# A change to a kernel

A Trainium2 kernel in raw Bass. Each change is traced through the code before it is run; then its result is given, and at the end why.

## The inputs

From the reference program:

~~~python
D_MODEL = 1024
BATCH = 1
SEQ = 512
DEPTH = 1
CTX_LEN = 256
GRID_W = 64
A_HEADS = 4
A_DK = 128
A_DV = 128
A_KW = A_HEADS * A_DK
A_VW = A_HEADS * A_DV
A_CHUNK = 64
B_WIDTH = 512
HYENA_ORDER = 2
HYENA_SHORT = 3
HYENA_EMB = 33
HYENA_BANDS = (HYENA_EMB - 1) // 2
HYENA_FFN = 64
HYENA_FAST_DECAY = 0.3
HYENA_SLOW_DECAY = 1.5
HYENA_TARGET = 1e-2
HYENA_SHIFT = 0.05
HYENA_L1_EPS = 1e-6
D_FF = 2816
N_MOD = 9
RMS_EPS = 1e-6
COL_V = 0
COL_FFW = COL_V + A_VW
COL_FBW = COL_FFW + A_KW
COL_Q = COL_FBW + A_KW
COL_G = COL_Q + A_KW
COL_HY = COL_G + A_VW
COL_MERGE = COL_HY + 3 * B_WIDTH
IN_COLS = COL_MERGE + 2 * D_MODEL
DEPTH_2 = 2
D_MIX = D_MODEL
HEAD_DIM = 64
CONV_CH = D_MIX // 4
CONV_K = 3
ATT_HEADS = D_MIX // 2 // HEAD_DIM
ATT_KV_HEADS = 2
ATT_GROUP = ATT_HEADS // ATT_KV_HEADS
WINDOW = 128
BLOCK = 128
GLA_HEADS = D_MIX // 4 // HEAD_DIM
GLA_DK = HEAD_DIM
GLA_DV = HEAD_DIM
GLA_RANK = 16
GLA_NORMALIZER = 16.0
GLA_CHUNK = 32
N_MOD_2 = 6
ROPE_BASE = 10000.0
def setup_inputs(seed=0):
    out = dict(first_inputs(seed))
    for name, value in second_inputs(seed + 1).items():
        if name != "x":
            out[name + "_2"] = value
    return out
def setup_inputs(seed=0):
    import zlib
    import numpy as np
    out = dict(_drawn_inputs(seed))
    spreads = {}
    factors = {'ctx': 8.0,
     'c_ctx': 8.0,
     'mod_b': 2.809,
     'hgrn_lb_logits': 8.0,
     'hyena_conv_b': 6.863,
     'hyena_freq1': 5.181,
     'hyena_freq2': 7.065,
     'b_mod_2': 2.707,
     'norm1_g_2': 3.669,
     'norm2_g_2': 18.112,
     'attn_sink_2': 64.0,
     'gla_gate_b_2': 5.022,
     'gla_norm_g_2': 37.866,
     'final_norm_g_2': 21.373}
    for name, (base, spread) in spreads.items():
        noise = np.random.default_rng([zlib.crc32(name.encode()), seed]).standard_normal(out[name].shape)
        drawn = base * np.exp(spread * noise) if base else spread * noise
        out[name] = __import__('jax').numpy.asarray(drawn.astype(out[name].dtype))
    for name, factor in factors.items():
        out[name] = (out[name] * factor).astype(out[name].dtype)
    return out
~~~

## The kernel

This version passes the check below. Parts that the changes do not touch are left out, as marked.

~~~python
from contextlib import ExitStack
from contextlib import contextmanager
import numpy as np
import concourse.bass as bass
from concourse import mybir
ALU = mybir.AluOpType
ACT = mybir.ActivationFunctionType
AX = mybir.AxisListType
F32 = mybir.dt.float32
F32R = mybir.dt.float32r
U8 = mybir.dt.uint8
I32 = mybir.dt.int32
P = 128
D = 1024
KC = D // P
NX = 512
NCTX = 256
NT = NX + NCTX
CH = P
XCH = NX // CH
ALLCH = NT // CH
F_THIRDS = (8, 8, 6)
DFF = sum(F_THIRDS) * P
EPS = 1e-6
# ... lines 25 to 28 left out
HD = 64
# ... lines 30 to 35 left out
VEC_AT = {}
# ... lines 37 to 41 left out
class Tally:
# ... lines 43 to 45 left out
    def now(self, name, more=0, share=1):
        base = self.n.get(name, 0) // share + more
        per = self.per.get(name, 0) // share
        return self.i * per + base if self.i is not None and per else base
    def passed(self, name, count=1):
        self.n[name] = self.n.get(name, 0) + count
    def next(self, name, count=1):
        self.passed(name, count)
        return self.now(name)
    @contextmanager
    def turns(self, i, turns, **per):
        before = dict(self.n)
# ... lines 58 to 65 left out
    def take(self, kind):
        self.passed(kind)
        return (self.n[kind] - 1) % 2
    def place(self, kind, back=0):
        return (self.n.get(kind, 0) - back) % 2
    def free(self, kind, back=0):
        return self.read(kind, back, 1)
    def read(self, kind, back=1, more=2):
        base = (self.n.get(kind, 0) - back) // 2 + more
        per = self.per.get(kind, 0) // 2
        return self.i * per + base if self.i is not None and per else base
def memory_map():
# ... lines 78 to 81 left out
        at[name] = top
        top += (words + 7) // 8 * 8
# ... lines 84 to 90 stand in the diff
        put(name, words)
    at["arena"] = top
    return at
def build(nc, ins, out, stop=None):
# ... lines 95 to 97 left out
    with ExitStack() as ctx:
# ... lines 99 to 101 left out
        def fixed(name, shape, dt=F32, parts=P):
            return at(name, shape, A[name], dt, parts)
        def arena(name, shape, words, dt=F32, parts=P):
            n = int(np.prod(shape)) if dt != U8 else int(np.prod(shape)) // 4
            assert words + n <= arena_words, (name, words, n, arena_words)
            return at(name, shape, A["arena"] + words, dt, parts)
        ident, ones, blk, rot = (fixed(n, [P]) for n in ("ident", "ones", "blk", "rot"))
        reset = fixed("reset", [NT])
        masks = fixed("masks", [2, 8, P], U8)
        amask = fixed("amask", [3 * P])
        vecs = fixed("vecs", [NVEC])
        mods = fixed("mods", [72, 2])
        cs = fixed("cs", [KC, 2])
        c4 = fixed("c4", [KC, 4], F32R)
        scv = fixed("scv", [KC, 2])
        hgv = fixed("hgv", [KC, 2])
        lb = fixed("lb", [4, 8])
# ... lines 119 to 124 stand in the diff
        wr_lo = fixed("wr_lo", [RING, D], F32R)
        H = fixed("H", [KC, NT])
        xx = (fixed("xx_hi", [KC, NX], F32R), fixed("xx_lo", [KC, NX], F32R))
        xc = (fixed("xc_hi", [KC, NCTX], F32R), fixed("xc_lo", [KC, NCTX], F32R))
# ... lines 129 to 132 left out
        xt = arena("xt", [2, NT], 16 * NT)
        rstd = arena("rstd", [NT], 18 * NT)
        sq = arena("sq", [2, NT], 16384)
        ssq = arena("ssq", [NT], 16384 + 2 * NT)
# ... lines 137 to 152 left out
        oab = (arena("oab_hi", [8, NX], 0, F32R), arena("oab_lo", [8, NX], 4096, F32R))
# ... lines 154 to 156 left out
        hu = at("hu", [4, P], A["lrs"])
# ... lines 158 to 160 left out
        def unit_space(tag, w, toks, nsub):
            r = {}
            for name, shape in (("lf", [NT]), ("cum", [NT]), ("eq", [NT]), ("ek", [NT]), ("ktok", [NT]),
# ... lines 164 to 173 left out
        vt1 = arena("vt1", [2, NT], 0)
        vtok1 = arena("vtok1", [ALLCH, 512], 8192)
# ... lines 176 to 182 stand in the diff
        mo = (arena("mo_hi", [8, NT], 0, F32R), arena("mo_lo", [8, NT], 8 * NT, F32R))
        u2, end2 = unit_space("u2", 0, NT, 2)
# ... lines 185 to 188 left out
        vtok2 = arena("vtok2", [ALLCH, 256], 12288)
        oacc2 = arena("oacc2", [2, NT], 13824)
        gg = arena("gg", [2, NT], 15360)
# ... lines 192 to 198 stand in the diff
        aq = arena("aq", [4, NT], 12288)
        akx = arena("akx", [NT], 12288 + 4 * NT)
        avt = arena("avt", [ALLCH, P], 12288 + 5 * NT)
# ... lines 202 to 210 left out
        def mslot(s):
            return ps[:, 2 + s, :]
        kdram = nc.dram_tensor("hyena_k", [18, P, 512], F32, kind="Internal").ap()
        n_tiles = ins["stream"].shape[0] if stop in (None, 9) else max(4, 4 + sum((72, 68, 64, 116, 28, 116, 28, 68, 0)[:stop]))
        def vec(name, i=0, n=1):
            a, _ = VEC_AT[name]
            return vecs[:, a + i:a + i + n]
        def semaphore(name):
            return ctx.enter_context(nc.semaphore(name))
# ... lines 220 to 222 left out
        misc_done = semaphore("misc_done")
        dve_step = semaphore("dve_step")
        act_step = semaphore("act_step")
# ... lines 226 to 233 left out
        root_ready = semaphore("root_ready")
# ... lines 235 to 248 left out
        decay_in = semaphore("decay_in")
        decay_ready = semaphore("decay_ready")
        ke_ready = semaphore("ke_ready")
        ex_in = semaphore("ex_in")
# ... lines 253 to 260 stand in the diff
        k_landed = semaphore("k_landed")
# ... lines 262 to 287 left out
        final_ready = semaphore("final_ready")
# ... lines 289 to 292 left out
        misc_free = [semaphore(f"misc_free{s}") for s in range(2)]
# ... lines 294 to 296 left out
        def pe_tile(pe, tally, groups, order=None):
# ... lines 298 to 340 left out
        def pe_x_tiles(pe, tally, count, with_ctx, order=None):
# ... lines 342 to 355 left out
        def act_proj(act, tally, dst, n, func=ACT.Copy, done=None):
# ... lines 357 to 369 left out
        def skip_tiles(tally, tiles, groups=None):
# ... lines 371 to 387 left out
        def pe_mod_columns(pe, tally, row, back=1):
# ... lines 389 to 397 left out
        def act_mod_input(act, tally, cname):
# ... lines 399 to 402 left out
            act.activation(c4[:, :, 0:4:2], cs[:, :, :], ACT.Copy).then_inc(c_hi, 1)
            act.wait_ge(c_hi, tally.next("c_hi"))
        def act_mod_tiles(act, tally, count):
            for _ in range(count):
                tally.passed("tile_used")
                split_tile(act, tally)
        def dve_mod_input(dve, tally):
            dve.wait_ge(c_hi, tally.next("c_hi"))
            dve.tensor_tensor(c4[:, :, 1:4:2], cs[:, :, :], c4[:, :, 0:4:2], ALU.subtract).then_inc(c_ready, 1)
# ... lines 412 to 417 left out
        def dve_mod_columns(dve, tally, bias, m):
            ms = tally.take("misc_done")
            dve.wait_ge(misc_done, tally.now("misc_done"))
            dve.tensor_tensor(mods[:, bass.ds(m, 4), :], mslot(ms)[:, 0:8].rearrange("p (j v) -> p j v", v=2),
# ... lines 422 to 427 stand in the diff
            act.activation(sq[:, place:place + 1, 0:n], H[:, bass.ds(m, 1), 0:n], ACT.Square).then_inc(sq_ready, 1)
            act.wait_ge(sq_ready, tally.next("sq_ready"))
        def dve_sum_start(dve, tally):
            for half in range(2):
                dve.memset(ssq[:, half * NT // 2:(half + 1) * NT // 2], 0.0).then_inc(ssq_step, 1)
                dve.wait_ge(ssq_step, tally.next("ssq_step"))
        def dve_sum(dve, tally, place, n):
# ... lines 435 to 441 stand in the diff
                act.wait_ge(slot_free[tally.place("group", 2)], tally.read("group", 2))
                for m in range(KC):
                    act.wait_ge(ssq_step, tally.next("ssq_step"))
# ... lines 445 to 475 stand in the diff
                dve.tensor_scalar(scv[:, :, :], mods[:, 8 * scale:8 * scale + 8, :], 1.0, None, ALU.add
                    ).then_inc(dve_step, 1)
                dve.wait_ge(dve_step, tally.next("dve_step"))
                if gain is not None:
                    dve.tensor_tensor(scv[:, :, :], scv[:, :, :],
                                              gain.unsqueeze(2).broadcast_to([P, KC, 2]), ALU.mult
                                                  ).then_inc(dve_step, 1)
                    dve.wait_ge(dve_step, tally.next("dve_step"))
            if not summed:
# ... lines 485 to 526 stand in the diff
            if with_mod:
                pe.wait_ge(c_ready, tally.now("c_ready"))
# ... lines 529 to 552 left out
        def act_ffn(act, tally, with_ctx, with_mod=False, last=False):
# ... lines 554 to 595 left out
        def dve_ffn(dve, tally, with_ctx, gate, factor, mod_bias=None):
# ... lines 597 to 642 left out
        def dve_residual(dve, tally, slot, m, with_ctx):
            for v, (a, b) in enumerate(((0, NX), (NX, NT))[:2 if with_ctx else 1]):
                ins = dve.scalar_tensor_tensor(out=H[:, bass.ds(m, 1), a:b], in0=gslot(slot)[:, a:b].unsqueeze(1),
# ... lines 646 to 651 left out
        def chunks(ap):
            return ap.rearrange("p (c t) -> p c t", t=CH)
        def unit(space, u, per_direction):
            two = (space["eq"], space["lf"]), (space["ek"], space["ktok"])
            U = dict(space)
# ... lines 657 to 730 left out
        def act_decays(act, tally, U, scale):
            end = 0 if U["bw"] else CH - 1
# ... lines 733 to 745 left out
        def act_unit_head(act, tally, U, toks, scale):
# ... lines 747 to 750 left out
            act.activation(U["ktok"][:, :], mslot(ms)[:, 0:NT], ACT.Copy).then_inc(misc_free[ms], 1)
# ... lines 752 to 760 left out
        def dve_cum(dve, tally, U):
            bw = U["bw"]
            cum, lf = U["cum"][:, :], U["lf"][:, :]
# ... lines 764 to 783 stand in the diff
            cum = halves(U["cum"][:, 0:toks], b)
            n = toks // (2 * b)
            a = cum[:, :, 1, 0:1] if U["bw"] else cum[:, :, 0, b - 1:b]
            a = a.broadcast_to([P, n, b])
            first, second = cum[:, :, 0, :], cum[:, :, 1, :]
            if U["bw"]:
                upper, lower = (first, a), (a, second)
            else:
                upper, lower = (a, first), (second, a)
            dve.tensor_tensor(x[:, :, 0, :], *upper, ALU.subtract).then_inc(ex_in, 1)
            dve.tensor_tensor(x[:, :, 1, :], *lower, ALU.subtract).then_inc(ex_in, 1)
            tally.passed("ex_in", 2)
        def dve_unit_head(dve, tally, U, q, k, toks):
            dve_seam(dve, tally, U, 0, toks)
            dve.wait_ge(decay_ready, tally.next("decay_ready"))
            dve.tensor_tensor(U["ek"][:, :], U["ek"][:, :], k[:, :], ALU.mult).then_inc(ke_ready, 1)
# ... lines 800 to 802 left out
        def dve_unit(dve, tally, U, q, k, nsub, toks, oacc, ahead, head):
# ... lines 804 to 827 left out
                dve.tensor_tensor(chunks(U["P"][:, j, 0:toks]), chunks(mslot(ms)[:, 0:toks]),
                                            ident[:, :].unsqueeze(1).broadcast_to([P, nch, CH]), ALU.mult
                                                ).then_inc(misc_free[ms], 1)
# ... lines 831 to 835 left out
            add = mslot(ms)
            for n_, c in enumerate(order[:5]):
# ... lines 838 to 845 left out
                else:
                    ins = dve.scalar_tensor_tensor(out=dst, in0=U["S"][:, n_, :], scalar=U["dec"][:, c:c + 1], in1=src,
# ... lines 848 to 868 left out
            if not bw:
                ins = dve.tensor_copy(oacc, mslot(ms)[:, 0:toks])
            else:
# ... lines 872 to 920 stand in the diff
            pe.wait_ge(misc_free[place], tally.free("misc_done"))
# ... lines 922 to 929 left out
            pe.wait_ge(misc_free[place], tally.free("misc_done"))
# ... lines 931 to 1021 left out
        def dve_filters(dve, tally):
# ... lines 1023 to 1046 left out
            bias = VEC_AT["mod_b"][0]
# ... lines 1048 to 1091 left out
        def pe_values(pe, tally, count, vt, order=None):
# ... lines 1093 to 1121 left out
        def pe_hgrn(pe, tally):
# ... lines 1123 to 1128 left out
            for u in range(8):
# ... lines 1130 to 1133 left out
                def head(nxt=u + 1):
                    return pe_unit_head(pe, tally, unit(u1, nxt, 4)) if nxt < 8 else None
# ... lines 1136 to 1142 stand in the diff
            act.wait_ge(tile_used, tally.now("tile_used"))
            act.activation(unit(u1, u, 4)["lf"][:, :], gslot(slot)[:, 0:NT], ACT.Sigmoid
# ... lines 1145 to 1147 left out
        def act_log_forget(act, tally, u):
            lf = unit(u1, u, 4)["lf"][:, :]
            act.wait_ge(f_ready, tally.next("f_ready"))
            act.activation(lf, lf, ACT.Ln).then_inc(lf_ready, 1)
            act.wait_ge(lf_ready, tally.next("lf_ready"))
        def act_hgrn(act, tally):
# ... lines 1154 to 1158 left out
            act.activation(lb[:, 0:2, :], lb[:, 0:2, :], ACT.Exp).then_inc(lb_exp, 1)
# ... lines 1160 to 1172 left out
            act.wait_ge(misc_free[tally.place("misc_done", 1)], tally.read("misc_done"))
            act.dma_start(dft[:, :, :], ins["dft"]).then_inc(dft_landed, 16)
# ... lines 1175 to 1181 stand in the diff
            dve.wait_ge(slot_free[tally.place("group", 1)], tally.read("group"))
            dve.tensor_scalar(f, f, lb[:, 3, u:u + 1], lb[:, 2, u:u + 1], ALU.mult, ALU.add).then_inc(dve_step, 1)
            dve.wait_ge(dve_step, tally.next("dve_step"))
            dve.tensor_scalar(k1[u % 2][:, :], f, -1.0, 1.0, ALU.mult, ALU.add).then_inc(f_ready, 1)
            dve.wait_ge(f_ready, tally.next("f_ready"))
        def dve_hgrn(dve, tally):
            a = vec("lbl", 0, 8)
            b = vec("lbl", 8, 8)
            dve.tensor_tensor(lb[:, 2, :], a, b, ALU.max).then_inc(dve_step, 1)
            dve.wait_ge(dve_step, tally.next("dve_step"))
            dve.tensor_tensor(lb[:, 0, :], a, lb[:, 2, :], ALU.subtract).then_inc(dve_step, 1)
            dve.wait_ge(dve_step, tally.next("dve_step"))
            dve.tensor_tensor(lb[:, 1, :], b, lb[:, 2, :], ALU.subtract).then_inc(lb_in, 1)
# ... lines 1195 to 1201 left out
            dve.tensor_tensor(lb[:, 1, :], lb[:, 0, :], lb[:, 1, :], ALU.add).then_inc(dve_step, 1)
            dve.wait_ge(dve_step, tally.next("dve_step"))
            dve.reciprocal(lb[:, 1, :], lb[:, 1, :]).then_inc(dve_step, 1)
            dve.wait_ge(dve_step, tally.next("dve_step"))
            dve.tensor_tensor(lb[:, 2, :], lb[:, 0, :], lb[:, 1, :], ALU.mult).then_inc(dve_step, 1)
            dve.wait_ge(dve_step, tally.next("dve_step"))
            dve.tensor_scalar(lb[:, 3, :], lb[:, 2, :], -1.0, 1.0, ALU.mult, ALU.add).then_inc(dve_step, 1)
# ... lines 1209 to 1214 left out
            for u in range(8):
# ... lines 1216 to 1222 left out
                    dve_unit_head(dve, tally, unit(u1, nxt, 4), q1[:, nxt % 4, :], k1[nxt % 2], NX)
                dve_unit(dve, tally, unit(u1, u, 4), q1[:, u % 4, :], k1[u % 2][:, :], 1, NX, oacc1[:, u % 4, :],
# ... lines 1225 to 1231 stand in the diff
            for g in range(4):
                for o in range(2):
                    pe.wait_ge(hv_ready, tally.next("hv_ready"))
                    place = tally.place("misc_done")
                    pe.wait_ge(misc_free[place], tally.free("misc_done"))
                    m = mslot(place)
                    for t in range(4):
                        last = pe.transpose(m[:, t * P:(t + 1) * P], hv[:, 0, t * P:(t + 1) * P], ident[:, :])
# ... lines 1240 to 1243 left out
                    pe.wait_ge(misc_free[place], tally.free("misc_done"))
# ... lines 1245 to 1281 left out
        def dve_hyena(dve, tally):
            dve.memset(hp[:, :, 0:514:513], 0.0).then_inc(edge_ready, 1)
            dve.wait_ge(edge_ready, 1)
            for g in range(4):
                skip_tiles(tally, 3)
                dve.wait_ge(slot_free[tally.place("group", 1)], tally.read("group"))
                for j in range(3):
# ... lines 1289 to 1292 left out
                    for tap in (1, 2):
                        ins = dve.scalar_tensor_tensor(out=hv[:, j, :], in0=hp[:, j, tap:tap + NX],
# ... lines 1295 to 1427 left out
        def pe_gla(pe, tally, toks):
# ... lines 1429 to 1432 left out
            pe.wait_ge(misc_free[place], tally.free("misc_done"))
            m = mslot(place)
            for k in range(KC):
                for pi, (w, part) in enumerate(((0, 0), (0, 1), (1, 0))):
                    for rhs, col, n in x_spans(k, True):
                        last = pe.matmul(m[0:32, col:col + n], lrs[w][:, k, :], rhs[part],
# ... lines 1439 to 1447 left out
            for u in range(4):
# ... lines 1449 to 1452 left out
                def head(nxt=u + 1):
# ... lines 1454 to 1460 stand in the diff
            act.dma_start(gatew[:, :, :], ins["gatew"][layer]).then_inc(gate_landed, 16)
            act.dma_start(lrw[:, :, :], ins["lrw"][layer]).then_inc(lrw_landed, 16)
            act.wait_ge(lrw_landed, 16 * (layer + 1))
            act.activation(lrs[0][:, :, :], lrw[:, :, :], ACT.Copy).then_inc(lrw_hi, 1)
# ... lines 1465 to 1467 left out
            for t in range(2):
# ... lines 1469 to 1471 left out
                act.activation(gq[:, t, :], gslot(slot)[:, 0:NT], ACT.Copy, scale=HD ** -0.5
# ... lines 1473 to 1477 left out
            for t in range(2):
                act_proj(act, tally, gg[:, t, 0:toks], toks, ACT.Silu)
            def soft(u, place, count):
                U = unit(u2, u, 2)
                x = U["ek"][:, :]
                act.wait_ge(misc_free[place], count)
                act.activation(x, U["lf"][:, :], ACT.Abs).then_inc(act_step, 1)
# ... lines 1485 to 1487 left out
                act.activation(x, x, ACT.Ln, bias=1.0).then_inc(ge_ready, 1)
# ... lines 1489 to 1491 left out
            for u in range(4):
                gate = []
                def ahead(li, nxt=u + 1):
# ... lines 1495 to 1497 left out
                        soft(nxt, *gate)
# ... lines 1499 to 1505 stand in the diff
            dve.wait_ge(lrw_hi, tally.next("lrw_hi"))
            dve.tensor_tensor(lrs[1][:, :, :], lrw[:, :, :], lrs[0][:, :, :], ALU.subtract).then_inc(lrw_ready, 1)
# ... lines 1508 to 1513 left out
            dve.tensor_copy(small[:, 0:1], vec("final_w")).then_inc(lr_ready, 1)
# ... lines 1515 to 1519 left out
            def gate(u):
                ms = tally.take("misc_done")
                dve.wait_ge(misc_done, tally.now("misc_done"))
                dve.tensor_scalar(unit(u2, u, 2)["lf"][:, :], mslot(ms)[:, 0:NT], vec("gate_b", 4 * layer + u), None,
                                  ALU.add).then_inc(misc_free[ms], 1)
                dve.wait_ge(misc_free[ms], tally.read("misc_done"))
            def log_gate(u):
                U = unit(u2, u, 2)
                dve.wait_ge(ge_ready, tally.next("ge_ready"))
                dve.scalar_tensor_tensor(out=U["lf"][:, :], in0=U["lf"][:, :], scalar=0.0, in1=U["ek"][:, :],
                                         op0=ALU.min, op1=ALU.subtract).then_inc(dve_step, 1)
# ... lines 1531 to 1536 left out
            for u in range(4):
# ... lines 1538 to 1543 left out
                        dve_cum(dve, tally, unit(u2, nxt, 2))
                def head(nxt=u + 1):
# ... lines 1546 to 1552 stand in the diff
                    act_proj(act, tally, cv[:, j, t, 0:toks], toks)
            for t in range(2):
                act.wait_ge(conv_ready, tally.next("conv_ready"))
                act.activation(mo[0][:, t, 0:toks], cy[:, 0:toks], ACT.Copy).then_inc(ohi_ready, 1)
                act.wait_ge(ohi_ready, tally.next("ohi_ready"))
        def dve_conv2(dve, tally, layer, toks):
# ... lines 1559 to 1564 left out
            for t in range(2):
                for a, b, sh in parts:
                    ins = dve.tensor_tensor(cu[:, a + sh:b + sh], cv[:, 0, t, a:b], cv[:, 1, t, a:b], ALU.mult)
                    ins.then_inc(dve_step, 1)
                    dve.wait_ge(dve_step, tally.next("dve_step"))
                for a, b, sh in parts:
                    w = 6 * layer
                    dve.tensor_scalar(cy[:, a:b], cu[:, a + sh - 1:b + sh - 1], vec("conv2_w", w + t), None,
                                              ALU.mult).then_inc(dve_step, 1)
                    dve.wait_ge(dve_step, tally.next("dve_step"))
                    for tap in (1, 2):
                        dve.scalar_tensor_tensor(out=cy[:, a:b], in0=cu[:, a + sh - 1 + tap:b + sh - 1 + tap],
                                                         scalar=vec("conv2_w", w + 2 * tap + t), in1=cy[:, a:b],
                                                         op0=ALU.mult, op1=ALU.add).then_inc(dve_step, 1)
# ... lines 1579 to 1668 left out
        def act_attention(act, tally, layer, toks):
# ... lines 1670 to 1685 left out
            def expo(i):
# ... lines 1687 to 1697 left out
                if lk:
                    act.activation(pr[:, i % 2, NCTX:NCTX + lk * P], sl[:, i % 2, 0:lk * P], ACT.Exp,
                                              bias=neg, scale=ATT_SCALE, accum_out=sums[:, 0:1]).then_inc(act_step, 1)
# ... lines 1701 to 1721 left out
        def dve_attention(dve, tally, layer, toks):
            skip_tiles(tally, 1)
            dve.wait_ge(rope_landed, 16 * (layer + 1))
            def rotate(dst, src, n):
# ... lines 1726 to 1733 left out
                ins = dve.tensor_tensor(dst[:, 0:NX], dst[:, 0:NX], arot[:, 0:NX], ALU.add)
# ... lines 1735 to 1828 left out
        first = [(vecs[:, :], ins["vecs"]), (fz[:, :], ins["fz"]), (fw1[:, :], ins["fw1"]), (fw2[:, :], ins["fw2"]),
# ... lines 1830 to 1864 left out
        def _(pe):
            tally = Tally()
            pe.wait_ge(first_landed, 16 * len(first))
            for stage in stages:
# ... lines 1869 to 1894 left out
                elif stage == "final":
                    pe_norm(pe, tally, False)
        @block.scalar
        def _(act):
            tally = Tally()
            act.wait_ge(first_landed, 16 * len(first))
            for s in range(RING):
                act.wait_ge(landed[s], 16)
                act.activation(wr_hi[:, s, :], raw[:, s, :], ACT.Copy).then_inc(tile_hi, 1)
                act.wait_ge(tile_hi, tally.next("tile_hi"))
            for stage in stages:
                if stage == "filters":
                    act_filters(act, tally)
                elif stage == "block1_ffn1":
# ... lines 1909 to 1921 stand in the diff
                elif stage[:-1] == "block2_mix":
                    toks = NT if stage[-1] == "0" else NX
                    layer = int(stage[-1])
                    if layer == 0:
                        act.wait_ge(ctx2_landed, 16)
                        act.wait_ge(final_ready, tally.next("final_ready", KC))
                    act_norm(act, tally, True, summed=layer == 1)
                    act_gla(act, tally, layer, toks)
                    act_conv2(act, tally, toks)
                    act_attention(act, tally, layer, toks)
# ... lines 1932 to 1938 stand in the diff
        @block.vector
        def _(dve):
            tally = Tally()
            for j, place in enumerate((*slot_free, *misc_free)):
                dve.memset(small[:, 56 + j:57 + j], 0.0).then_inc(place, 1)
            dve.wait_ge(first_landed, 16 * len(first))
            for stage in stages:
                if stage == "filters":
                    dve_filters(dve, tally)
                    dve.wait_ge(third_landed, 16 * len(third))
                    for m in range(KC):
                        dve.tensor_tensor(H[:, m, 0:NX], H[:, m, 0:NX], pos[:, m, :], ALU.add).then_inc(dve_step, 1)
# ... lines 1951 to 1966 left out
                elif stage[:-1] == "block2_mix":
# ... lines 1968 to 1971 left out
                    dve_norm(dve, tally, True, 0, 1, gain=vec("n1g", 8 * layer, 8),
                             summed=layer == 1)
# ... lines 1974 to 1990 left out
ATT_SCALE = HD ** -0.5
# ... lines 1992 to 2014 left out
def _tables():
# ... lines 2016 to 2065 left out
    C = np.cos(a)
    S = -np.sin(a)
    S[:, 0] = np.where(n % 2 == 0, 1.0, -1.0)
    t["dft"] = np.concatenate([C, S], 1).reshape(4, P, 1024).transpose(1, 0, 2).astype(np.float32).copy()
    inv = np.concatenate([2 * C, 2 * S], 1)
# ... lines 2071 to 2104 left out
    for layer in range(2):
# ... lines 2106 to 2162 left out
~~~

## The check

Each version is built for the chip and then run in the instruction-level simulator with its race detector on. The run must end, and the outputs must be finite and agree with the reference within bounds. A version can fail by a data race, a semaphore race, a deadlock, NaN or inf, wrong values, a read of memory that it has not written, or a refusal by the build. The simulator fills memory that was never written with NaN and refuses most reads of bytes that still belong to an earlier tile. The race detector takes semaphore waits and drains, with what follows from them, as order. Queue order serves between TensorE's matmuls and transposes, except in the row-tile case below; on another engine it does not order a compute instruction's write after an earlier compute instruction's read, whatever the distance. It also counts as data races, when nothing orders them, two engines on one PSUM bank and 32-partition quadrant, reads included; two matmuls from different row tiles of one tiling mode into one bank and quadrant; and two Pool instructions in which different Q7 cores both read or both write the same 16 partitions, the cores being counted from each operand's start partition. A wait on an engine's compute instruction covers its earlier compute instructions. Most reads of SBUF or PSUM bytes last written under another tensor's name are refused, padding included.

## Change 1, to the kernel above

~~~diff
--- before.py
+++ after.py
@@ -84,7 +84,7 @@
     for name, words in (
         ("ident", P), ("ones", P), ("blk", P), ("rot", P), ("reset", NT), ("masks", 2 * 8 * P // 4),
         ("amask", 3 * P), ("vecs", NVEC), ("mods", 144), ("cs", 16), ("c4", 32),
-        ("scv", 16), ("hgv", 16), ("lb", 32), ("small", 64), ("mx", 48), ("dec", 16), ("lrs", 512),
+        ("scv", 16), ("hgv", 16), ("lb", 32), ("small", 64), ("mx", 48), ("dec", 16), ("inv", 32), ("lrs", 512),
         ("raw", RING * D), ("wr_hi", RING * D), ("wr_lo", RING * D),
         ("H", KC * NT), ("xx_hi", KC * NX), ("xx_lo", KC * NX), ("xc_hi", KC * NCTX), ("xc_lo", KC * NCTX),
     ):
@@ -119,6 +119,7 @@
         small = fixed("small", [64])
         mx = fixed("mx", [ATT_HEADS, 6])
         dec = fixed("dec", [2, 8])
+        inv = fixed("inv", [32])
         lrs = (at("lrs_hi", [KC, 32], A["lrs"], F32R), at("lrs_lo", [KC, 32], A["lrs"] + 256, F32R))
         raw = fixed("raw", [RING, D])
         wr_hi = fixed("wr_hi", [RING, D], F32R)
@@ -176,7 +177,7 @@
         q1 = arena("q1", [4, NX], 11264)
         oacc1 = arena("oacc1", [4, NX], 13312)
         g1s = arena("g1s", [4, NX], 15360)
-        hn = arena("hn", [3, NX], 17408)
+        hsq1 = arena("hsq1", [4, NX], 2048)
         masks32 = arena("masks32", [2, 8, P], 15360, I32)
         yy = (arena("y_hi", [8, NX], 8192, F32R), arena("y_lo", [8, NX], 12288, F32R))
         mg = arena("mg", [4, NX], 16384)
@@ -192,7 +193,7 @@
         lr = arena("lr", [NT], 16896, parts=32)
         gatew = arena("gatew", [4, P], 17664, parts=32)
         lrw = arena("lrw", [KC, 32], 18176)
-        hn2 = arena("hn2", [3, NT], 0)
+        hsq2 = arena("hsq2", [2, NT], 0)
         cv = arena("cv", [3, 2, NT], 12288)
         cu = arena("cu", [772], 12288 + 6 * NT)
         cy = arena("cy", [NT], 12288 + 6 * NT + 776)
@@ -253,8 +254,7 @@
         ex_out = semaphore("ex_out")
         z_ready = semaphore("z_ready")
         nsq_ready = semaphore("nsq_ready")
-        nroot_ready = semaphore("nroot_ready")
-        oraw_ready = semaphore("oraw_ready")
+        inv_ready = semaphore("inv_ready")
         ohi_ready = semaphore("ohi_ready")
         mix_ready = semaphore("mix_ready")
         dft_landed = semaphore("dft_landed")
@@ -422,6 +422,42 @@
                               vecs[:, bass.ds(m + bias, 4)].unsqueeze(2).broadcast_to([P, 4, 2]), ALU.add
                 ).then_inc(misc_free[ms], 1)
             dve.wait_ge(misc_free[ms], tally.read("misc_done"))
+        def pe_token_sums(pe, tally, squares, columns):
+            place = tally.place("misc_done")
+            pe.wait_ge(misc_free[place], tally.free("misc_done"))
+            m = mslot(place)
+            at_chunk = 0
+            for sq_part, n in squares:
+                for c in range(n // P):
+                    last = pe.matmul(m[:, 2 * at_chunk:2 * at_chunk + 2], sq_part[:, c * P:(c + 1) * P], columns,
+                                     start=True, stop=True)
+                    at_chunk += 1
+            last.then_inc(misc_done, 1)
+            tally.passed("misc_done")
+        def pe_spread(pe, tally, first, n):
+            place = tally.place("misc_done")
+            pe.wait_ge(misc_free[place], tally.free("misc_done"))
+            m = mslot(place)
+            for c in range(n // P):
+                k = first + c
+                last = pe.matmul(m[:, c * P:(c + 1) * P], inv[:, 2 * k:2 * k + 2].unsqueeze(2).broadcast_to([P, 2, HD]),
+                                 ident[:, :], start=True, stop=True)
+            last.then_inc(misc_done, 1)
+            tally.passed("misc_done")
+        def act_root(act, tally, columns):
+            tally.take("misc_done")
+            act.wait_ge(misc_free[tally.place("misc_done", 1)], tally.read("misc_done"))
+            act.activation(inv[:, 0:columns], inv[:, 0:columns], ACT.Sqrt).then_inc(root_ready, 1)
+            act.wait_ge(root_ready, tally.next("root_ready"))
+        def dve_inverse(dve, tally, columns, width):
+            ms = tally.take("misc_done")
+            dve.wait_ge(misc_done, tally.now("misc_done"))
+            dve.tensor_scalar(inv[:, 0:columns], mslot(ms)[:, 0:columns], 1.0 / width, EPS, ALU.mult, ALU.add
+                ).then_inc(misc_free[ms], 1)
+            dve.wait_ge(misc_free[ms], tally.read("misc_done"))
+            dve.wait_ge(root_ready, tally.next("root_ready"))
+            dve.reciprocal(inv[:, 0:columns], inv[:, 0:columns]).then_inc(inv_ready, 1)
+            dve.wait_ge(inv_ready, tally.next("inv_ready"))
         def act_square(act, tally, m, place, n):
             act.wait_ge(slot_free[tally.place("group", 1)], tally.read("group", 1))
             act.wait_ge(ssq_step, tally.next("ssq_step"))
@@ -435,7 +471,7 @@
             dve.wait_ge(sq_ready, tally.next("sq_ready"))
             dve.tensor_tensor(ssq[:, 0:n], ssq[:, 0:n], sq[:, place, 0:n], ALU.add).then_inc(ssq_step, 1)
             dve.wait_ge(ssq_step, tally.next("ssq_step"))
-        def act_norm(act, tally, with_ctx, final=False, summed=False):
+        def act_norm(act, tally, with_ctx, shift=0, final=False, summed=False):
             n = NT if with_ctx else NX
             if not summed:
                 act.wait_ge(slot_free[tally.place("group", 1)], tally.read("group", 1))
@@ -445,31 +481,30 @@
                     act.activation(sq[:, m % 2, 0:n], H[:, m, 0:n], ACT.Square).then_inc(sq_ready, 1)
                     act.wait_ge(sq_ready, tally.next("sq_ready"))
                 tally.passed("ssq_step", 2)
-            tally.take("misc_done")
-            act.wait_ge(misc_free[tally.place("misc_done", 1)], tally.read("misc_done"))
-            act.activation(rstd[:, 0:n], rstd[:, 0:n], ACT.Sqrt).then_inc(root_ready, 1)
-            act.wait_ge(root_ready, tally.next("root_ready"))
+            act_root(act, tally, 2 * n // P)
+            ms = tally.take("misc_done")
+            act.wait_ge(misc_done, tally.now("misc_done"))
+            act.activation(rstd[:, 0:n], mslot(ms)[:, 0:n], ACT.Copy).then_inc(misc_free[ms], 1)
+            act.wait_ge(misc_free[ms], tally.read("misc_done"))
             if final:
                 return
             for m in range(KC):
                 act.wait_ge(xt_ready, tally.next("xt_ready"))
-                ins = act.activation(xx[0][:, m, :], xt[:, m % 2, 0:NX], ACT.Copy)
+                ins = act.activation(xx[0][:, m, :], xt[:, m % 2, 0:NX], ACT.Identity,
+                                     bias=mods[:, 8 * shift + m, 0:1])
                 if with_ctx:
                     ins.then_inc(act_step, 1)
                     act.wait_ge(act_step, tally.next("act_step"))
-                    ins = act.activation(xc[0][:, m, :], xt[:, m % 2, NX:NT], ACT.Copy)
+                    ins = act.activation(xc[0][:, m, :], xt[:, m % 2, NX:NT], ACT.Identity,
+                                         bias=mods[:, 8 * shift + m, 1:2])
                 ins.then_inc(xhi_ready, 1)
                 act.wait_ge(xhi_ready, tally.next("xhi_ready"))
         def pe_norm(pe, tally, with_ctx):
+            n = NT if with_ctx else NX
             pe.wait_ge(ssq_step, tally.next("ssq_step", KC + 2))
-            place = tally.place("misc_done")
-            pe.wait_ge(misc_free[place], tally.free("misc_done"))
-            m = mslot(place)
-            last = pe.matmul(m[:, 0:NX], ones[:, :], ssq[:, 0:NX], start=True, stop=True)
-            if with_ctx:
-                last = pe.matmul(m[:, NX:NT], ones[:, :], ssq[:, NX:NT], start=True, stop=True)
-            last.then_inc(misc_done, 1)
-            tally.passed("misc_done")
+            pe_token_sums(pe, tally, [(ssq, n)], ones[:, 0:2])
+            pe.wait_ge(inv_ready, tally.next("inv_ready"))
+            pe_spread(pe, tally, 0, n)
         def dve_norm(dve, tally, with_ctx, shift=0, scale=0, gain=None, final=None, summed=False):
             n = NT if with_ctx else NX
             if final is None:
@@ -485,42 +520,40 @@
                 dve_sum_start(dve, tally)
                 for m in range(KC):
                     dve_sum(dve, tally, m % 2, n)
-            ms = tally.take("misc_done")
-            dve.wait_ge(misc_done, tally.now("misc_done"))
-            dve.tensor_scalar(rstd[:, 0:n], mslot(ms)[:, 0:n], 1.0 / D, EPS, ALU.mult, ALU.add
-                ).then_inc(misc_free[ms], 1)
-            dve.wait_ge(misc_free[ms], tally.read("misc_done"))
-            dve.wait_ge(root_ready, tally.next("root_ready"))
-            dve.reciprocal(rstd[:, 0:n], rstd[:, 0:n]).then_inc(dve_step, 1)
-            dve.wait_ge(dve_step, tally.next("dve_step"))
+            dve_inverse(dve, tally, 2 * n // P, D)
+            tally.take("misc_done")
+            dve.wait_ge(misc_free[tally.place("misc_done", 1)], tally.read("misc_done"))
             def low(m):
                 dve.wait_ge(xhi_ready, tally.next("xhi_ready"))
-                ins = dve.tensor_tensor(xx[1][:, m, :], xt[:, m % 2, 0:NX], xx[0][:, m, :], ALU.subtract)
+                ins = dve.scalar_tensor_tensor(out=xx[1][:, m, :], in0=xt[:, m % 2, 0:NX],
+                                               scalar=mods[:, 8 * shift + m, 0:1], in1=xx[0][:, m, :],
+                                               op0=ALU.add, op1=ALU.subtract)
                 if with_ctx:
-                    ins = dve.tensor_tensor(xc[1][:, m, :], xt[:, m % 2, NX:NT], xc[0][:, m, :], ALU.subtract)
+                    ins = dve.scalar_tensor_tensor(out=xc[1][:, m, :], in0=xt[:, m % 2, NX:NT],
+                                                   scalar=mods[:, 8 * shift + m, 1:2], in1=xc[0][:, m, :],
+                                                   op0=ALU.add, op1=ALU.subtract)
                 ins.then_inc(x_ready, 1)
                 dve.wait_ge(x_ready, tally.next("x_ready"))
             for m in range(KC):
                 if final is not None:
-                    dve.tensor_tensor(H[:, m, 0:n], H[:, m, 0:n], rstd[:, 0:n], ALU.mult).then_inc(dve_step, 1)
-                    dve.wait_ge(dve_step, tally.next("dve_step"))
-                    dve.tensor_scalar(H[:, m, 0:n], H[:, m, 0:n], final[:, m:m + 1], None, ALU.mult
-                        ).then_inc(final_ready, 1)
-                    dve.wait_ge(final_ready, tally.next("final_ready"))
+                    dve.scalar_tensor_tensor(out=H[:, m, 0:n], in0=H[:, m, 0:n], scalar=final[:, m:m + 1],
+                                             in1=rstd[:, 0:n], op0=ALU.mult, op1=ALU.mult).then_inc(final_ready, 1)
+                    tally.passed("final_ready")
                     continue
-                dve.tensor_tensor(xt[:, m % 2, 0:n], H[:, m, 0:n], rstd[:, 0:n], ALU.mult).then_inc(dve_step, 1)
-                dve.wait_ge(dve_step, tally.next("dve_step"))
-                ins = dve.tensor_scalar(xt[:, m % 2, 0:NX], xt[:, m % 2, 0:NX], scv[:, m, 0:1],
-                                          mods[:, 8 * shift + m, 0:1], ALU.mult, ALU.add)
+                ins = dve.scalar_tensor_tensor(out=xt[:, m % 2, 0:NX], in0=H[:, m, 0:NX], scalar=scv[:, m, 0:1],
+                                               in1=rstd[:, 0:NX], op0=ALU.mult, op1=ALU.mult)
                 if with_ctx:
-                    ins = dve.tensor_scalar(xt[:, m % 2, NX:NT], xt[:, m % 2, NX:NT], scv[:, m, 1:2],
-                                              mods[:, 8 * shift + m, 1:2], ALU.mult, ALU.add)
+                    ins = dve.scalar_tensor_tensor(out=xt[:, m % 2, NX:NT], in0=H[:, m, NX:NT],
+                                                   scalar=scv[:, m, 1:2], in1=rstd[:, NX:NT],
+                                                   op0=ALU.mult, op1=ALU.mult)
                 ins.then_inc(xt_ready, 1)
                 dve.wait_ge(xt_ready, tally.next("xt_ready"))
                 if m:
                     low(m - 1)
             if final is None:
                 low(KC - 1)
+            else:
+                dve.wait_ge(final_ready, tally.now("final_ready"))
         def pe_ffn(pe, tally, with_ctx, with_mod=False):
             x_before = tally.n.get("x_ready", 0)
             tally.passed("x_ready", KC)
@@ -764,20 +797,18 @@
             if not bw:
                 dve.tensor_tensor_scan(cum, reset[:, :], lf, 0.0, ALU.mult, ALU.add).then_inc(dve_step, 1)
                 dve.wait_ge(dve_step, tally.next("dve_step"))
-                end = CH - 1
+                last = chunks(cum)[:, :, CH - 1:CH].broadcast_to([P, ALLCH, CH])
+                dve.tensor_tensor(chunks(U["ek"][:, :]), last, chunks(cum), ALU.subtract).then_inc(decay_in, 1)
+                dve.wait_ge(decay_in, tally.next("decay_in"))
             else:
-                fwd = U["ek"][:, :]
+                fwd = U["ktok"][:, :]
                 dve.tensor_tensor_scan(fwd, reset[:, :], lf, 0.0, ALU.mult, ALU.add).then_inc(dve_step, 1)
                 dve.wait_ge(dve_step, tally.next("dve_step"))
+                dve.tensor_tensor(U["ek"][:, :], fwd, lf, ALU.subtract).then_inc(dve_step, 1)
+                dve.wait_ge(dve_step, tally.next("dve_step"))
                 total = chunks(fwd)[:, :, CH - 1:CH].broadcast_to([P, ALLCH, CH])
-                dve.tensor_tensor(chunks(cum), total, chunks(fwd), ALU.subtract).then_inc(dve_step, 1)
-                dve.wait_ge(dve_step, tally.next("dve_step"))
-                dve.tensor_tensor(cum, cum, lf, ALU.add).then_inc(dve_step, 1)
-                dve.wait_ge(dve_step, tally.next("dve_step"))
-                end = 0
-            last = chunks(cum)[:, :, end:end + 1].broadcast_to([P, ALLCH, CH])
-            dve.tensor_tensor(chunks(U["ek"][:, :]), last, chunks(cum), ALU.subtract).then_inc(decay_in, 1)
-            dve.wait_ge(decay_in, tally.next("decay_in"))
+                dve.tensor_tensor(chunks(cum), total, chunks(U["ek"][:, :]), ALU.subtract).then_inc(decay_in, 1)
+                dve.wait_ge(decay_in, tally.next("decay_in"))
         def dve_seam(dve, tally, U, li, toks):
             b = LEVELS[li]
             x = halves(U["ex"][:, li % 2, 0:toks], b)
@@ -872,49 +903,43 @@
                 ins = dve.tensor_tensor(oacc, mslot(ms)[:, 0:toks], oacc, ALU.add)
             ins.then_inc(misc_free[ms], 1)
             dve.wait_ge(misc_free[ms], tally.read("misc_done"))
-        def pe_head_norm(pe, tally, count, n, mat, sqt):
+        def pe_head_norm(pe, tally, count, n, columns, squares):
+            pe.wait_ge(nsq_ready, tally.next("nsq_ready", count))
+            pe_token_sums(pe, tally, [(squares[:, h, :], n) for h in range(count)], columns)
+            pe.wait_ge(inv_ready, tally.next("inv_ready"))
             for h in range(count):
-                pe.wait_ge(nsq_ready, tally.next("nsq_ready"))
-                place = tally.place("misc_done")
-                pe.wait_ge(misc_free[place], tally.free("misc_done"))
-                m = mslot(place)
-                last = pe.matmul(m[:, 0:NX], mat, sqt[:, 0, 0:NX], start=True, stop=True)
-                if n > NX:
-                    last = pe.matmul(m[:, NX:n], mat, sqt[:, 0, NX:n], start=True, stop=True)
-                last.then_inc(misc_done, 1)
-                tally.passed("misc_done")
-        def act_head_norm(act, tally, count, n, sqt, oacc, out_pair, first):
+                pe_spread(pe, tally, h * n // P, n)
+        def act_head_norm(act, tally, count, n, squares, oacc, gates, out_pair, first):
+            act.wait_ge(misc_free[tally.place("misc_done", 1)], tally.read("misc_done"))
             for h in range(count):
-                act.wait_ge(misc_free[tally.place("misc_done", 1)], tally.read("misc_done"))
-                act.activation(sqt[:, 0, 0:n], oacc[:, h, 0:n], ACT.Square).then_inc(nsq_ready, 1)
+                act.activation(squares[:, h, 0:n], oacc[:, h, 0:n], ACT.Square).then_inc(nsq_ready, 1)
                 act.wait_ge(nsq_ready, tally.next("nsq_ready"))
-                tally.take("misc_done")
-                act.wait_ge(misc_free[tally.place("misc_done", 1)], tally.read("misc_done"))
-                act.activation(sqt[:, 1, 0:n], sqt[:, 1, 0:n], ACT.Sqrt).then_inc(nroot_ready, 1)
-                act.wait_ge(nroot_ready, tally.next("nroot_ready"))
-                act.wait_ge(oraw_ready, tally.next("oraw_ready"))
-                act.activation(out_pair[0][:, first + h, 0:n], sqt[:, 2, 0:n], ACT.Copy).then_inc(ohi_ready, 1)
+            act_root(act, tally, 2 * count * n // P)
+            for h in range(count):
+                ms = tally.take("misc_done")
+                act.wait_ge(misc_free[ms], tally.read("misc_done"))
+                act.activation(out_pair[0][:, first + h, 0:n], gates[:, h, 0:n], ACT.Copy).then_inc(ohi_ready, 1)
                 act.wait_ge(ohi_ready, tally.next("ohi_ready"))
-        def dve_head_norm(dve, tally, count, n, width, sqt, oacc, gates, w, out_pair, first):
+        def dve_head_norm(dve, tally, count, n, width, oacc, gates, w, out_pair, first):
+            for h in range(count):
+                dve.scalar_tensor_tensor(out=gates[:, h, 0:n], in0=oacc[:, h, 0:n], scalar=w, in1=gates[:, h, 0:n],
+                                         op0=ALU.mult, op1=ALU.mult).then_inc(dve_step, 1)
+                dve.wait_ge(dve_step, tally.next("dve_step"))
+            dve_inverse(dve, tally, 2 * count * n // P, width)
+            def low(h):
+                dve.wait_ge(ohi_ready, tally.next("ohi_ready"))
+                dve.tensor_tensor(out_pair[1][:, first + h, 0:n], gates[:, h, 0:n], out_pair[0][:, first + h, 0:n],
+                                  ALU.subtract).then_inc(mix_ready, 1)
+                dve.wait_ge(mix_ready, tally.next("mix_ready"))
             for h in range(count):
                 ms = tally.take("misc_done")
                 dve.wait_ge(misc_done, tally.now("misc_done"))
-                dve.tensor_scalar(sqt[:, 1, 0:n], mslot(ms)[:, 0:n], 1.0 / width, EPS, ALU.mult, ALU.add
+                dve.tensor_tensor(gates[:, h, 0:n], gates[:, h, 0:n], mslot(ms)[:, 0:n], ALU.mult
                     ).then_inc(misc_free[ms], 1)
                 dve.wait_ge(misc_free[ms], tally.read("misc_done"))
-                dve.wait_ge(nroot_ready, tally.next("nroot_ready"))
-                dve.reciprocal(sqt[:, 1, 0:n], sqt[:, 1, 0:n]).then_inc(dve_step, 1)
-                dve.wait_ge(dve_step, tally.next("dve_step"))
-                dve.tensor_tensor(sqt[:, 2, 0:n], oacc[:, h, 0:n], sqt[:, 1, 0:n], ALU.mult).then_inc(dve_step, 1)
-                dve.wait_ge(dve_step, tally.next("dve_step"))
-                dve.scalar_tensor_tensor(out=sqt[:, 2, 0:n], in0=sqt[:, 2, 0:n], scalar=w,
-                                                    in1=gates[:, h, 0:n], op0=ALU.mult, op1=ALU.mult
-                                                        ).then_inc(oraw_ready, 1)
-                dve.wait_ge(oraw_ready, tally.next("oraw_ready"))
-                dve.wait_ge(ohi_ready, tally.next("ohi_ready"))
-                dve.tensor_tensor(out_pair[1][:, first + h, 0:n], sqt[:, 2, 0:n],
-                                             out_pair[0][:, first + h, 0:n], ALU.subtract).then_inc(mix_ready, 1)
-                dve.wait_ge(mix_ready, tally.next("mix_ready"))
+                if h:
+                    low(h - 1)
+            low(count - 1)
         def pe_filters(pe, tally):
             pe.wait_ge(c_ready, tally.next("c_ready"))
             place = tally.place("misc_done")
@@ -1136,7 +1161,7 @@
                 ktok_ready = pe_unit(pe, tally, unit(u1, u, 4), q1[:, h, :], k1[u % 2][:, :],
                                      lambda c, h=h: vtok1[:, c, h * P:(h + 1) * P], 1, NX, ktok_ready, ahead, head)
             pe_x_tiles(pe, tally, 4, False)
-            pe_head_norm(pe, tally, 4, NX, ones[:, :], hn)
+            pe_head_norm(pe, tally, 4, NX, ones[:, 0:2], hsq1)
         def act_forget(act, tally, u):
             tally.passed("tile_used")
             slot = tally.take("group")
@@ -1175,7 +1200,7 @@
             act.dma_start(idft[:, :, :], ins["idft"]).then_inc(dft_landed, 16)
             for h in range(4):
                 act_proj(act, tally, g1s[:, h, :], NX, ACT.Silu)
-            act_head_norm(act, tally, 4, NX, hn, oacc1, oab, 0)
+            act_head_norm(act, tally, 4, NX, hsq1, oacc1, g1s, oab, 0)
         def dve_forget(dve, tally, u):
             skip_tiles(tally, 1)
             f = unit(u1, u, 4)["lf"][:, :]
@@ -1225,7 +1250,7 @@
                          ahead, head if u < 7 else None)
             skip_tiles(tally, 4)
             dve.wait_ge(slot_free[tally.place("group", 1)], tally.read("group"))
-            dve_head_norm(dve, tally, 4, NX, P, hn, oacc1, g1s, vec("hgrn_w"), oab, 0)
+            dve_head_norm(dve, tally, 4, NX, P, oacc1, g1s, vec("hgrn_w"), oab, 0)
         def pe_hyena(pe, tally):
             pe.wait_ge(dft_landed, 32)
             pe_x_tiles(pe, tally, 3, False)
@@ -1454,7 +1479,7 @@
                     return pe_unit_head(pe, tally, unit(u2, nxt, 2)) if nxt < 4 else None
                 ktok_ready = pe_unit(pe, tally, unit(u2, u, 2), gq[:, t, :], gk[:, t, :],
                                      lambda c, t=t: vtok2[:, c, t * P:(t + 1) * P], 2, toks, ktok_ready, ahead, head)
-            pe_head_norm(pe, tally, 2, toks, blk[:, :], hn2)
+            pe_head_norm(pe, tally, 2, toks, blk[:, 0:P:HD], hsq2)
         def act_gla(act, tally, layer, toks):
             with_ctx = toks == NT
             act.wait_ge(arena_free, tally.next("arena_free"))
@@ -1499,7 +1524,7 @@
                     elif nxt < 4 and li == 6:
                         act_unit_head(act, tally, unit(u2, nxt, 2), toks, 1.0 / 16.0)
                 act_unit(act, tally, unit(u2, u, 2), 2, toks, 1.0 / 16.0, ahead)
-            act_head_norm(act, tally, 2, toks, hn2, oacc2, mo, 6)
+            act_head_norm(act, tally, 2, toks, hsq2, oacc2, gg, mo, 6)
         def dve_gla(dve, tally, layer, toks):
             dve.tensor_copy(small[:, 0:1], vec("final_w")).then_inc(arena_free, 1)
             dve.wait_ge(arena_free, tally.next("arena_free"))
@@ -1546,7 +1571,7 @@
                     dve_unit_head(dve, tally, unit(u2, nxt, 2), gq[:, nxt % 2, :], gk[:, nxt % 2, :], toks)
                 dve_unit(dve, tally, unit(u2, u, 2), gq[:, u % 2, :], gk[:, u % 2, :], 2, toks,
                          oacc2[:, u % 2, 0:toks], ahead, head if u < 3 else None)
-            dve_head_norm(dve, tally, 2, toks, HD, hn2, oacc2, gg, vec("gla_w", layer), mo, 6)
+            dve_head_norm(dve, tally, 2, toks, HD, oacc2, gg, vec("gla_w", layer), mo, 6)
         def act_conv2(act, tally, toks):
             for j in range(3):
                 for t in range(2):
@@ -1909,13 +1934,13 @@
                     act_norm(act, tally, True)
                     act_ffn(act, tally, True)
                 elif stage == "block1_mix":
-                    act_norm(act, tally, True, summed=True)
+                    act_norm(act, tally, True, 3, summed=True)
                     act_hgrn(act, tally)
                     act_hyena(act, tally)
                     act_merge(act, tally)
                 elif stage == "block1_ffn2":
                     act_mod_input(act, tally, "cvec2")
-                    act_norm(act, tally, False, summed=True)
+                    act_norm(act, tally, False, 6, summed=True)
                     act_ffn(act, tally, False, with_mod=True)
                     act.dma_start(H[:, :, NX:NT], ins["ctx2"]).then_inc(ctx2_landed, 16)
                     act_norm(act, tally, False, final=True, summed=True)
@@ -1932,7 +1957,7 @@
                     act_out2(act, tally, toks)
                 elif stage[:-1] == "block2_ffn":
                     with_ctx = stage[-1] == "0"
-                    act_norm(act, tally, with_ctx, summed=True)
+                    act_norm(act, tally, with_ctx, 3, summed=True)
                     act_ffn(act, tally, with_ctx, with_mod=with_ctx, last=not with_ctx)
                 elif stage == "final":
                     act_norm(act, tally, False, final=True, summed=True)
~~~

### Trace

1. The diff, hunk by hunk.
 - `inv`: 32 new words in the fixed area, 128 bytes per partition.
 - `hn` (17408) becomes `hsq1` [4,512] at 2048. `hn2` becomes `hsq2` [2,768] at 0.
 - `nroot_ready` and `oraw_ready` go; `inv_ready` comes.
 - New `pe_token_sums`, `pe_spread`, `act_root` and `dve_inverse` on mslot 0/1, `misc_done`, `misc_free` and `root_ready`.
 - `act_norm`/`pe_norm`/`dve_norm`: two misc turns instead of one. ACT writes `rstd`, the shift moves to an Identity bias, and the final multiply is fused.
 - `dve_cum`: backward scratch moves from `ek` to `ktok`, with one fewer pass.
 - Head norm: batched. `gates` (`g1s`, `gg`) now hold the product in place of `sqt[:, 2]`.
 - Call sites: `shift` 0/3/6/3, and columns `ones[:, 0:2]` and `blk[:, 0:P:HD]`.

2. Column counts. Norm with context: 768/128 = 6 chunks, 12 columns; `2 * n // P` = 12. HGRN: 4*4 = 16 chunks, 32 columns, exactly `inv`. GLA with context: 12 chunks, 24 columns; with 512 tokens 16. `pe_spread` first: h*4 in HGRN (0, 4, 8, 12), h*6 in GLA with context (0, 6). These match `at_chunk`.

3. Values. `lhsT = sq_part[:, c*P:(c+1)*P]` with two columns gives [128 tokens, 2]. Each matmul has `start=True` and nothing accumulates, so clearing the bank's bits loses nothing; the data of earlier columns stays, as the Trainium skill's PSUM page says. The spread gives out[m, t] = inv[t, 2k + m//64], the right layout for both `ones` and `blk`. Its 128-column outputs each stay in one bank. A stationary operand with a zero step inside the row encodes as ordinary step/count pairs; partitions still come from dim 0.

4. Misc turns in a norm. Take n = 0. PE waits `misc_free[0]` >= 1 and sums, `misc_done` = 1. DVE takes 0, reads, `misc_free[0]` = 2. ACT waits for that (read = 2) and does Sqrt. DVE does the reciprocal, `inv_ready` = 1. PE waits for it, then `misc_free[1]` >= 1, and spreads, `misc_done` = 2. ACT takes slot 1, waits for 2, copies, `misc_free[1]` = 2. DVE waits for that. All three tallies advance by 2. A parity shift is absorbed, since `place`, `free` and `read` derive from n.

5. Is ACT's write of `rstd` ordered after old users of those bytes? It follows the spread, which follows `inv_ready` (DVE's earlier work), and ACT waited on its own `root_ready`. Closed.

6. `xt` slot reuse: at m, the write of `xt[:, m % 2]` follows `low(m-2)` (run in trip m-1), which waited for `xhi_ready`. At m = 2 that is ACT's read of 0; at m = 7 `low(5)` is done. `mods` as bias on ACT: the `xt_ready` wait covers the DVE writes. Value: ACT gives round(xt+shift) and low gives (xt+shift)-hi. The printed DVE call for block2_mix has shift 0, matching ACT's default. The other DVE calls are left out; 3 and 6 fit groups of three modulation rows.

7. Final norm: eight fused instructions on disjoint `H[:, m]`, each incrementing `final_ready`. `tally.passed` runs eight times, then one wait with `now`. Closed.

8. `dve_cum` backward: ek = fwd - lf and cum = total - ek equal the former formulas. `ktok` as scratch depends on which bytes `unit` gives it and when PE last reads them; lines 657 to 730 are left out, so this stays open.

9. Head norm, HGRN buffers. `hsq1` occupies 2048..4096. ACT writes `oab_hi` h = 0..3 at 0..2048 and DVE writes `oab_lo` at 4096..6144, so there is no overlap. ACT squares after `misc_free` of the last unit output, which follows PE's and DVE's unit work. Before DVE changes `g1s` it waits on `slot_free`, incremented with ACT's last projection. Closed.

10. Head norm, GLA, h = 0 and 1. DVE: wait `misc_done`, `gates[:, h] *= mslot`, `misc_free`. ACT: wait `misc_free[ms]`, copy `gates[:, h, 0:n]` into `out_pair[0]`, `ohi_ready`. DVE `low(h)`: wait `ohi_ready`, then read `gates[:, h, 0:n]` again and increment `mix_ready`. Formerly the low part read `sqt[:, 2]`, in `hn2` at 0..2304, and `gates` was last read before `oraw_ready`, for which ACT waited. Now the last reads of `gg` come after ACT's last head-norm wait.

11. Who overwrites `gg` next? `gg` is at 15360..16896. `cv` is [3,2,768] from 12288, piece j*2+t at 12288 + 768*(2j+t). Piece 4 (`cv[:, 2, 0]`) starts at 15360 and is `gg[0]`; piece 5 at 16128 is `gg[1]`. `act_conv2` follows `act_head_norm` directly and writes with `act_proj(act, tally, cv[:, j, t, 0:toks], toks)`. So ACT writes over bytes that DVE's `low(0)` and `low(1)` read.

12. Is ACT held by `mix_ready`? `act_head_norm` ends with a wait on `ohi_ready`, ACT's own increment. `act_conv2` has no wait on DVE before the six projections; its `conv_ready` wait comes after all of them. `misc_free` for h = 1 is incremented by DVE's multiply, before `low(0)` and `low(1)` are even issued.

13. Could the weight stream hold ACT through DVE? Tiles 4 and 5 need PE, and PE needs `wr_lo`. If DVE made `wr_lo`, the ring might carry an order. But `skip_tiles(tally, ...)` takes no engine, and the vector block shows no start-up split beside ACT's `wr_hi` loop; DVE only tallies tiles. The bodies of `pe_x_tiles` and `act_proj` are left out, yet projection slots are released by ACT itself. PE's last DVE wait in `pe_spread` for h = 1 is `inv_ready` or an earlier `misc_free`, again before the lows. No printed edge runs from `low` to the `cv` writes.

14. Actual distance: four or more projections usually separate them, so values may be right. The detector counts waits, not time, so distance does not close it. The HGRN analogue (`low(3)` reading `g1s` at 16896..17408 against Hyena's buffers) cannot be checked, as those addresses are left out. `hsq2` against `mo[0][:, 0..1]` at 0..1536 is ordered by `misc_free` and `conv_ready`.

15. Weighing. Sums, spread, counts and slots hold. Two things remain: `ktok` as scratch, undecided, and the reuse of `gg` as `cv[:, 2, :]`, where the printed code shows a DVE read and an ACT write without an order. The in-place product lengthened the life of `gates` past the removed `oraw_ready` handshake. The forecast is a data race report at `gg`/`cv`, unless a hidden wait covers it.

Verdict before the run: it fails with a data race (chance of passing: 24 in 100).

### Result

The version was refused by the build.

~~~text
AssertionError: matmul: the stationary operand (lhsT) lowers to [[32, 128], [1, 2], [0, 64]], which must be a [K, M] pattern with exactly one free dimension (got 3 dims including the partition dim); slice or rearrange lhsT so its free dims merge (the compiler back end: "RHS AP can only have one free dimension")
  line 1889, in build: @block.tensor
  line 1898, in _: pe_norm(pe, tally, True)
  line 507, in pe_norm: pe_spread(pe, tally, 0, n)
  line 443, in pe_spread: last = pe.matmul(m[:, c * P:(c + 1) * P], inv[:, 2 * k:2 * k + 2].unsqueeze(2).broadcast_to([P, 2, HD]),
~~~

## Trying a fix

The message refuses the stationary operand of `pe_spread`: `[32, 128]` is the partition dim over `inv`'s 32-word rows, and `[1, 2]` and `[0, 64]` are two free dims, for the two columns and their `HD` copies. A step of 1 followed by a step of 0 cannot merge into one run of 128. The change's line with `broadcast_to([P, 2, HD])` sets it off, first in `pe_norm`; the head norms call the same helper. Step 3 took that operand to be encodable. A repair can lay the 128 values out in SBUF. The squares have room of the right size: `ssq` holds 12 * 64 = 768 words, `hsq1` 32 * 64 = 2048, `hsq2` 24 * 64 = 1536, and their sums are finished once DVE has waited for `misc_done`. So `dve_inverse` can write the reciprocals there, broadcast, and `inv_ready` hands them to PE, with no new space.

~~~diff
--- before.py
+++ after.py
@@ -435,11 +435,10 @@
             last.then_inc(misc_done, 1)
             tally.passed("misc_done")
-        def pe_spread(pe, tally, first, n):
+        def pe_spread(pe, tally, spread, n):
             place = tally.place("misc_done")
             pe.wait_ge(misc_free[place], tally.free("misc_done"))
             m = mslot(place)
             for c in range(n // P):
-                k = first + c
-                last = pe.matmul(m[:, c * P:(c + 1) * P], inv[:, 2 * k:2 * k + 2].unsqueeze(2).broadcast_to([P, 2, HD]),
+                last = pe.matmul(m[:, c * P:(c + 1) * P], spread[:, c * P:(c + 1) * P],
                                  ident[:, :], start=True, stop=True)
             last.then_inc(misc_done, 1)
@@ -450,5 +449,5 @@
             act.activation(inv[:, 0:columns], inv[:, 0:columns], ACT.Sqrt).then_inc(root_ready, 1)
             act.wait_ge(root_ready, tally.next("root_ready"))
-        def dve_inverse(dve, tally, columns, width):
+        def dve_inverse(dve, tally, columns, width, spreads):
             ms = tally.take("misc_done")
             dve.wait_ge(misc_done, tally.now("misc_done"))
@@ -457,5 +456,9 @@
             dve.wait_ge(misc_free[ms], tally.read("misc_done"))
             dve.wait_ge(root_ready, tally.next("root_ready"))
-            dve.reciprocal(inv[:, 0:columns], inv[:, 0:columns]).then_inc(inv_ready, 1)
+            each = columns // len(spreads)
+            for h, spread in enumerate(spreads):
+                ins = dve.reciprocal(spread.rearrange("p (j d) -> p j d", d=HD),
+                                     inv[:, each * h:each * (h + 1)].unsqueeze(2).broadcast_to([P, each, HD]))
+            ins.then_inc(inv_ready, 1)
             dve.wait_ge(inv_ready, tally.next("inv_ready"))
         def act_square(act, tally, m, place, n):
@@ -505,5 +508,5 @@
             pe_token_sums(pe, tally, [(ssq, n)], ones[:, 0:2])
             pe.wait_ge(inv_ready, tally.next("inv_ready"))
-            pe_spread(pe, tally, 0, n)
+            pe_spread(pe, tally, ssq, n)
         def dve_norm(dve, tally, with_ctx, shift=0, scale=0, gain=None, final=None, summed=False):
             n = NT if with_ctx else NX
@@ -521,5 +524,5 @@
                 for m in range(KC):
                     dve_sum(dve, tally, m % 2, n)
-            dve_inverse(dve, tally, 2 * n // P, D)
+            dve_inverse(dve, tally, 2 * n // P, D, [ssq[:, 0:n]])
             tally.take("misc_done")
             dve.wait_ge(misc_free[tally.place("misc_done", 1)], tally.read("misc_done"))
@@ -909,5 +912,5 @@
             pe.wait_ge(inv_ready, tally.next("inv_ready"))
             for h in range(count):
-                pe_spread(pe, tally, h * n // P, n)
+                pe_spread(pe, tally, squares[:, h, :], n)
         def act_head_norm(act, tally, count, n, squares, oacc, gates, out_pair, first):
             act.wait_ge(misc_free[tally.place("misc_done", 1)], tally.read("misc_done"))
@@ -921,10 +924,10 @@
                 act.activation(out_pair[0][:, first + h, 0:n], gates[:, h, 0:n], ACT.Copy).then_inc(ohi_ready, 1)
                 act.wait_ge(ohi_ready, tally.next("ohi_ready"))
-        def dve_head_norm(dve, tally, count, n, width, oacc, gates, w, out_pair, first):
+        def dve_head_norm(dve, tally, count, n, width, squares, oacc, gates, w, out_pair, first):
             for h in range(count):
                 dve.scalar_tensor_tensor(out=gates[:, h, 0:n], in0=oacc[:, h, 0:n], scalar=w, in1=gates[:, h, 0:n],
                                          op0=ALU.mult, op1=ALU.mult).then_inc(dve_step, 1)
                 dve.wait_ge(dve_step, tally.next("dve_step"))
-            dve_inverse(dve, tally, 2 * count * n // P, width)
+            dve_inverse(dve, tally, 2 * count * n // P, width, [squares[:, h, 0:n] for h in range(count)])
             def low(h):
                 dve.wait_ge(ohi_ready, tally.next("ohi_ready"))
@@ -1251,5 +1254,5 @@
             skip_tiles(tally, 4)
             dve.wait_ge(slot_free[tally.place("group", 1)], tally.read("group"))
-            dve_head_norm(dve, tally, 4, NX, P, oacc1, g1s, vec("hgrn_w"), oab, 0)
+            dve_head_norm(dve, tally, 4, NX, P, hsq1, oacc1, g1s, vec("hgrn_w"), oab, 0)
         def pe_hyena(pe, tally):
             pe.wait_ge(dft_landed, 32)
@@ -1572,5 +1575,5 @@
                 dve_unit(dve, tally, unit(u2, u, 2), gq[:, u % 2, :], gk[:, u % 2, :], 2, toks,
                          oacc2[:, u % 2, 0:toks], ahead, head if u < 3 else None)
-            dve_head_norm(dve, tally, 2, toks, HD, oacc2, gg, vec("gla_w", layer), mo, 6)
+            dve_head_norm(dve, tally, 2, toks, HD, hsq2, oacc2, gg, vec("gla_w", layer), mo, 6)
         def act_conv2(act, tally, toks):
             for j in range(3):
~~~

Every stationary slice is now one contiguous run of 128 words. The overwrite follows PE's sums through `misc_done`, PE reads it after `inv_ready`, and a later writer is behind the copies that wait for the spreads. Turn and semaphore counts are unchanged. The broadcast input of `reciprocal` is a small risk. The larger one was hidden by the refusal: step 11's `gg` against `cv`, with no printed order, and step 8's `ktok`. A data race there is more likely than not. Chance of passing: 36 in 100.

The patched version failed with a data race.

~~~text
RaceCondition: Single-core race (core 0)
WRITE(cv_154) without proper synchronization with prior op READ(gg_149) which is DVE instruction #1336, but this WRITE is only synchronized with DVE instructions through #1335.
Prior Instruction I-21667 : DVE TensorTensor wait:S[ohi_ready]>=9 out=[dt.float32r@mo_lo_134_set+4608:[[6144, 128], [1, 768]]] in=[dt.float32@gg_149_set:[[1536, 128], [1, 768]], dt.float32r@mo_hi_133_set+4608:[[6144, 128], [1, 768]]] op=AluOpType.subtract  update:S[mix_ready]++1
Current Instruction I-15426 : ACT Activation wait:S[tile_used]>=333 out=[dt.float32@cv_154_set+3072:[[4608, 128], [1, 768]]] in=[dt.float32@ps_set:[[4096, 128], [1, 768]], 0, 1, 0] func=ActivationFunctionType.Copy  update:S[slot_free0]++1
~~~

### A second try, on top of the first

The first fault is gone: the build took the stationary operand, and the simulator reached the mix of block 2. The new message is the fault that step 12 described. The prior read is `low(0)`: its output `mo_lo` at word 4608 = 6 * 768 is piece 6, and it reads `gg` from word 0. The current write, `cv` plus 3072 = 4 * 768, is `cv[:, 2, 0]`, at 12288 + 3072 = 15360, where `gg` starts. ACT is synchronised with DVE through instruction #1335 only. The change lets `low` read `gates` again after ACT's last wait on DVE. ACT needs a signal for the last `low`, and `low(1)` and HGRN's `g1s` need it too. ACT keeps no full count of `mix_ready`, as the printed ACT code never waits for it, so a semaphore of its own serves, given by a DVE write to the idle `inv`.

~~~diff
--- before.py
+++ after.py
@@ -256,4 +256,5 @@
         nsq_ready = semaphore("nsq_ready")
         inv_ready = semaphore("inv_ready")
+        gates_read = semaphore("gates_read")
         ohi_ready = semaphore("ohi_ready")
         mix_ready = semaphore("mix_ready")
@@ -924,4 +925,5 @@
                 act.activation(out_pair[0][:, first + h, 0:n], gates[:, h, 0:n], ACT.Copy).then_inc(ohi_ready, 1)
                 act.wait_ge(ohi_ready, tally.next("ohi_ready"))
+            act.wait_ge(gates_read, tally.next("gates_read"))
         def dve_head_norm(dve, tally, count, n, width, squares, oacc, gates, w, out_pair, first):
             for h in range(count):
@@ -944,4 +946,6 @@
                     low(h - 1)
             low(count - 1)
+            dve.memset(inv[:, 0:1], 0.0).then_inc(gates_read, 1)
+            dve.wait_ge(gates_read, tally.next("gates_read"))
         def pe_filters(pe, tally):
             pe.wait_ge(c_ready, tally.next("c_ready"))
~~~

The `memset` follows DVE's wait on the last `mix_ready`, so ACT's wait covers every `low` before any `cv` or Hyena write. No cycle arises: the lows need only ACT's `ohi_ready`, incremented before it waits. `inv` is idle, its reads closed by `inv_ready`, and the next `dve_inverse` rewrites it. With two semaphores removed and two added, the total is the old one. What remains is the unrun tail: the rest of layer 0, layer 1, the final norm and the comparison of values. Chance of passing: 83 in 100.

The patched version passed the check.

The run confirms both repairs together; the patched version was not run on a chip. Both faults are cured, but the second patch orders more than the race asks: ACT waits for both lows before all six `cv` projections, though only pieces 4 and 5 lie on `gg`. "HGRN's `g1s` need it too" is unproven, since Hyena's addresses are left out. That ACT "keeps no full count of `mix_ready`" also guesses at left-out lines.

## Why change 1 failed

The build's message gives the first rule: lhsT must be a [K, M] pattern with exactly one free dimension. Before the change the head norms passed `ones[:, :]` and `blk[:, :]` as stationary operands, whole rows with one free dimension.

The second rule is the race detector's: an engine may write bytes that another engine has read only if waits or drains, with what follows from them, order the write after that read. A wait on a later event of the writer's own, such as `ohi_ready` on ACT, gives no such order. Before the change the low part read `sqt[:, 2]`, away from `cv`, and ACT waited for `oraw_ready` after the last read of `gates`.

On a chip. The build refuses this version, so no program exists and nothing reaches a chip.

The trace in hindsight. Step 3 went wrong: "A stationary operand with a zero step inside the row encodes as ordinary step/count pairs". It assumed that whatever an access pattern can describe, a matmul accepts as its stationary operand. It checked the partition dimension and the values and never counted the free dimensions. Step 15 then put the spread among the things that hold. So the verdict was right that the version fails, but the build refused it before the race detector could run.

Steps 10 to 13 named a second fault, and the run of the first try bore them out: with the operand mended, the detector reported the race between `low` and ACT's write of `cv[:, 2, 0]`. Step 14 was right that distance does not close it. Step 8 left `ktok` open; the patched version keeps that scratch as it is and passed.

To carry over. When a change gives a matmul a broadcast or rearranged stationary operand, write its lowered [step, count] list and check that the free dimensions merge into exactly one.
